# A change to a kernel

A Trainium2 kernel in Tile. Each change is traced through the code before it is run; then its result is given, and at the end why.

## The inputs

From the reference program:

~~~python
D_MODEL = 1024
BATCH = 1
SEQ = 1024
DEPTH = 1
GRID_W = 64
CTX_LEN = 256
N_HEADS = 8
N_KV_HEADS = 2
HEAD_DIM = 64
GQA_GROUP = N_HEADS // N_KV_HEADS
ATT_WIDTH = N_HEADS * HEAD_DIM
KV_WIDTH = N_KV_HEADS * HEAD_DIM
CONV_WIDTH = D_MODEL - ATT_WIDTH
CONV_GROUPS = 8
CONV_K = 3
WINDOW = 128
BLOCK = 128
ROPE_THETA = 10000.0
N_EXPERTS = 16
EC_CAPACITY_FACTOR = 2
D_EXPERT = 1024
EPS = 1e-6
IN_WIDTH = ATT_WIDTH + 2 * KV_WIDTH + 3 * CONV_WIDTH
SPLIT_POINTS = [ATT_WIDTH, ATT_WIDTH + KV_WIDTH, ATT_WIDTH + 2 * KV_WIDTH,
                ATT_WIDTH + 2 * KV_WIDTH + CONV_WIDTH, ATT_WIDTH + 2 * KV_WIDTH + 2 * CONV_WIDTH]
kernel_name = "hybrid_dit_swa_shortconv_ecmoe"
_drawn_inputs = setup_inputs
def setup_inputs(seed: int = 0) -> dict:
    key = jax.random.key(seed)
    ks = jax.random.split(key, 17)
    D = D_MODEL
    nrm = jax.random.normal
    f32 = jnp.float32
    return {
        "x": nrm(ks[0], (BATCH, SEQ, D), f32),
        "c": nrm(ks[1], (BATCH, D), f32),
        "ctx": nrm(ks[2], (BATCH, CTX_LEN, D), f32),
        "c_ctx": nrm(ks[3], (D,), f32),
        "w_ada": nrm(ks[4], (DEPTH, D, 6 * D), f32) * (0.5 * D ** -0.5),
        "b_ada": nrm(ks[5], (DEPTH, 6 * D), f32) * 0.01,
        "g_mix": 1.0 + 0.1 * nrm(ks[6], (DEPTH, D), f32),
        "w_in": nrm(ks[7], (DEPTH, D, IN_WIDTH), f32) * D ** -0.5,
        "conv_w": nrm(ks[8], (DEPTH, CONV_K, CONV_WIDTH), f32) * CONV_K ** -0.5,
        "sink": nrm(ks[9], (DEPTH, N_HEADS), f32),
        "w_out": nrm(ks[10], (DEPTH, D, D), f32) * D ** -0.5,
        "g_ffn": 1.0 + 0.1 * nrm(ks[11], (DEPTH, D), f32),
        "w_router": nrm(ks[12], (DEPTH, D, N_EXPERTS), f32) * D ** -0.5,
        "w_gate": nrm(ks[13], (DEPTH, N_EXPERTS, D, D_EXPERT), f32) * D ** -0.5,
        "w_up": nrm(ks[14], (DEPTH, N_EXPERTS, D, D_EXPERT), f32) * D ** -0.5,
        "w_down": nrm(ks[15], (DEPTH, N_EXPERTS, D_EXPERT, D), f32) * D_EXPERT ** -0.5,
        "g_final": 1.0 + 0.1 * nrm(ks[16], (D,), f32),
    }
def setup_inputs(seed=0):
    import zlib
    import numpy as np
    out = dict(_drawn_inputs(seed))
    spreads = {}
    factors = {'ctx': 3.72, 'b_ada': 4.745, 'sink': 8.0, 'g_ffn': 3.268}
    for name, (base, spread) in spreads.items():
        noise = np.random.default_rng([zlib.crc32(name.encode()), seed]).standard_normal(out[name].shape)
        drawn = base * np.exp(spread * noise) if base else spread * noise
        out[name] = __import__('jax').numpy.asarray(drawn.astype(out[name].dtype))
    for name, factor in factors.items():
        out[name] = (out[name] * factor).astype(out[name].dtype)
    return out
~~~

## The kernel

This version passes the check below. Parts that the changes do not touch are left out, as marked.

~~~python
import math
from contextlib import ExitStack
import numpy as np
import concourse.bass as bass
import concourse.tile as tile
from concourse import mybir
from concourse._compat import with_exitstack
F32 = mybir.dt.float32
F32R = mybir.dt.float32r
BF = mybir.dt.bfloat16
I32 = mybir.dt.int32
AF = mybir.ActivationFunctionType
OP = mybir.AluOpType
AX = mybir.AxisListType
ET = mybir.EngineType
D = 1024
S = 1024
CTX = 256
NH = 8
HD = 64
NE = 16
CAP = 128
EPS = 1e-6
NT = S // 128
KC = D // 128
QW = 512
# ... lines 27 to 33 stand in the diff
        self.free_list = list(range(n))
        self.count = 0
        self.names = {}
    def get(self, shape, dtype, name, slot=None):
        assert slot is not None or self.free_list, sorted(self.names.values())
        i = self.free_list.pop(0) if slot is None else slot
        self.count += 1
        self.names[i] = name
        t = self.pool.tile([128, 2048], dtype, tag=f"slot{i}", name=f"{name}_{self.count}")
        return shaped(t, shape), i
    def put(self, *slots):
        for s in slots:
            assert s not in self.free_list
            self.free_list.append(s)
            self.names.pop(s, None)
def shaped(t, shape):
    v = t[:, :math.prod(shape)]
    if len(shape) == 2:
        v = v.rearrange("p (a b) -> p a b", a=shape[0])
    elif len(shape) == 3:
        v = v.rearrange("p (a b c) -> p a b c", a=shape[0], b=shape[1])
    return v
def weave(streams):
    left = [[g, 0.0, total] for g, total in streams]
    while left:
        s = min(left, key=lambda q: q[1] / q[2])
        try:
# ... lines 61 to 66 stand in the diff
               dbg=None):
    nc = tc.nc
    consts = ctx.enter_context(tc.tile_pool(name="consts", bufs=1))
    big = ctx.enter_context(tc.tile_pool(name="big", bufs=1))
    work = ctx.enter_context(tc.tile_pool(name="work", bufs=1))
    psum = ctx.enter_context(tc.tile_pool(name="psum", bufs=1, space=bass.MemoryType.PSUM))
    dram = ctx.enter_context(tc.tile_pool(name="dram", bufs=1, space=bass.MemoryType.DRAM))
    ctx.enter_context(tc.manual_schedule(engines={ET.PE}))
    slots = Slots(big, NSLOT)
    x_t = x.rearrange("o (t p) d -> (o t) p d", p=128)
    cx_t = cx.rearrange("o (t p) d -> (o t) p d", p=128)
    out_t = out.rearrange("o (t p) d -> (o t) p d", p=128)
    wada_k = w_ada.rearrange("o (k p) f -> (o k) p f", p=128)
    win_v = w_in.rearrange("o (k p) f -> p (o k) f", p=128)
    wout_v = w_out.rearrange("o (k p) f -> p (o k) f", p=128)
# ... lines 82 to 89 stand in the diff
        return psum.tile([128, 512], F32, tag=f"C{i}", name=name)
    flip = [0]
    def p1n(name, n=2):
        flip[0] = (flip[0] + 1) % n
        return p1(flip[0], name)
    mm = nc.tensor.matmul
    def load_pair(src, i, name):
        t, s = slots.get((2, D), F32, name)
        nc.sync.dma_start(t, src.rearrange("o (t p) d -> p (o t) d", p=128)[:, 2 * i:2 * i + 2, :])
        return t, s
    ctx_tiles = load_pair(cx, 0, "cxt")
    ident = consts.tile([128, 128], F32, name="ident")
    nc.sync.dma_start(ident, ident_in)
    small = consts.tile([128, 128], F32, name="small")
    nc.sync.dma_start(small[0:8], c.rearrange("o (k p) -> (o k) p", p=128))
    nc.sync.dma_start(small[8:16], c_ctx.rearrange("(k p) -> k p", p=128))
    nc.sync.dma_start(small[16:32], b_ada[:, 0:2 * D].rearrange("o (k p) -> (o k) p", p=128))
# ... lines 107 to 109 left out
    for k in range(KC):
        t, s = slots.get((2 * D,), F32, "wa")
        nc.sync.dma_start(t, wada_k[k][:, 0:2 * D])
        wa.append((t, s))
    wkv_r, s_wkvr = slots.get((8, 256), F32, "wkvr")
    nc.sync.dma_start(wkv_r, win_v[:, :, QW:768])
    xp = [load_pair(x, i, "xt") for i in range(2)]
    ropet = work.tile([128, NT, 3, 32], F32, tag="early", name="ropet")
    nc.sync.dma_start(ropet, rope)
    ssq = consts.tile([128, 16], F32, name="ssq")
    rstd = consts.tile([128, 16], F32, name="rstd")
# ... lines 121 to 129 stand in the diff
    nc.vector.tensor_copy(smallT, ps[:, :52])
    gmixT = smallT[:, 32:40]
    convT_w = smallT[:, 40:52]
    silu_c = consts.tile([128, 16], F32, name="silu_c")
    nc.scalar.activation(silu_c, smallT[:, 0:16], AF.Silu)
    cst = consts.tile([128, 8, 4], F32R, name="cst")
    for j in range(2):
        sl = silu_c[:, 8 * j:8 * j + 8]
        nc.vector.tensor_copy(cst[:, :, 2 * j], sl)
        nc.vector.tensor_tensor(cst[:, :, 2 * j + 1], sl, cst[:, :, 2 * j].bitcast(F32), op=OP.subtract)
    def rms(t, col, junk):
# ... lines 141 to 143 left out
        nc.vector.tensor_scalar(h, ssq[:, col:col + 1], 0.5 / D, 0.5 * EPS, op0=OP.mult, op1=OP.add)
        nc.vector.tensor_scalar(ntmi[:, col:col + 1], h.bitcast(I32), 1, None, op0=OP.logical_shift_right)
        nc.vector.tensor_scalar(y.bitcast(I32), ntmi[:, col:col + 1], -1, 0x5f3759df - 0x400000 - 2 ** 31,
                                op0=OP.mult, op1=OP.add)
        for _ in range(3):
            nc.vector.tensor_scalar(a, y, y, h, op0=OP.mult, op1=OP.mult)
            nc.vector.tensor_scalar(y, a, 1.5, y, op0=OP.subtract, op1=OP.mult)
    def norm_tiles(pairs, c0):
        n = 2 * len(pairs)
        for i in range(n):
            nc.scalar.activation(w4("junk"), pairs[i // 2][0][:, i % 2], AF.Square, accum_out=ssq[:, c0 + i:c0 + i + 1])
        h, a, y = ntmp[:, 0, c0:c0 + n], ntmp[:, 1, c0:c0 + n], rstd[:, c0:c0 + n]
        nc.vector.tensor_scalar(h, ssq[:, c0:c0 + n], 0.5 / D, 0.5 * EPS, op0=OP.mult, op1=OP.add)
        nc.vector.tensor_scalar(ntmi[:, c0:c0 + n], h.bitcast(I32), 1, None, op0=OP.logical_shift_right)
        nc.vector.tensor_scalar(y.bitcast(I32), ntmi[:, c0:c0 + n], -1, 0x5f3759df - 0x400000 - 2 ** 31,
                                op0=OP.mult, op1=OP.add)
        for _ in range(3):
            nc.vector.tensor_tensor(a, y, y, op=OP.mult)
            nc.vector.tensor_tensor(a, a, h, op=OP.mult)
            nc.vector.scalar_tensor_tensor(y, a, 1.5, y, op0=OP.subtract, op1=OP.mult)
        for i in range(n):
            t = pairs[i // 2][0][:, i % 2]
            nc.vector.tensor_scalar(t, t, rstd[:, c0 + i:c0 + i + 1], None, op0=OP.mult)
    def split(name, src, shape):
        hi, s1 = slots.get(shape, F32R, name + "h")
        lo, s2 = slots.get(shape, F32R, name + "l")
        nc.scalar.copy(hi, src)
        nc.vector.tensor_tensor(lo, src, hi.bitcast(F32), op=OP.subtract)
        return hi, lo, s1, s2
    pm = [p2(0, "pm0"), p2(1, "pm1")]
    for k in range(KC):
        t, s = wa[k]
        hi, lo, s1, s2 = split("wa", t, (2 * D,))
# ... lines 177 to 206 left out
    def hT_slots(n, name):
        return [slots.get((4, n), F32R, name + a) for a in ("h", "l", "h", "l")]
    def build_hT(tiles, j, hT, k):
        n = 128 * len(tiles)
        ps = p1n("ps_xt", 3)
        for i, t in enumerate(tiles):
            nc.tensor.transpose(ps[:, i * 128:(i + 1) * 128], t[:, k * 128:(k + 1) * 128], ident)
        hf = w4("hf", (n,))
        hi, lo = hT[2 * (k // 4)][0][:, k % 4], hT[2 * (k // 4) + 1][0][:, k % 4]
        if k % 2:
            nc.scalar.activation(hf, ps[:, :n], AF.Identity, scale=mscale[:, k, j:j + 1], bias=mshift[:, k, j:j + 1])
            nc.vector.tensor_copy(hi, hf)
            nc.vector.tensor_tensor(lo, hf, hi.bitcast(F32), op=OP.subtract)
        else:
            nc.vector.tensor_scalar(hf, ps[:, :n], mscale[:, k, j:j + 1], mshift[:, k, j:j + 1],
                                    op0=OP.mult, op1=OP.add)
            nc.scalar.copy(hi, hf)
            nc.gpsimd.tensor_tensor(lo, hf, hi.bitcast(F32), op=OP.subtract)
    def hl(hT, k, tok):
        g, kk = divmod(k, 4)
        return hT[2 * g][0][:, kk, tok], hT[2 * g + 1][0][:, kk, tok]
    kcv, s_kc = slots.get((1536,), F32R, "kcv")
    KCx = kcv[:, 0:1024].rearrange("p (a b c) -> p a b c", a=2, b=2)
    VCx = kcv[:, 1024:1536].rearrange("p (a b) -> p a b", a=2)
    vx, s_vx = slots.get((8, 256), F32R, "vx")
    KX, s_kx = zip(*[slots.get((2, S), F32R, "kx") for _ in range(2)])
    wkv_h, wkv_l, skv1, skv2 = split("wkv", wkv_r, (8, 256))
    slots.put(s_wkvr)
    def proj_kv(hT, banks, k):
        for i in range(2 * len(banks)):
            hi, lo = hl(hT, k, slice(i * 128, (i + 1) * 128))
            ps = banks[i // 2][:, (i % 2) * 256:(i % 2) * 256 + 256]
# ... lines 239 to 246 stand in the diff
            nc.vector.tensor_tensor(out1[:, m].rearrange("p (h d) -> p h d", d=32), v[i].rearrange("p (h d) -> p h d", d=32),
                                    tab[:, :, 0].to_broadcast([128, 2 * n, 32]), op=OP.mult)
            nc.vector.tensor_tensor(t2[:, m].rearrange("p (h d) -> p h d", d=HD), v[i].rearrange("p (h d) -> p h d", d=HD),
                                    tab[:, 0, 1:3].rearrange("p a b -> p (a b)").unsqueeze(1).to_broadcast([128, n, HD]),
                                    op=OP.mult)
# ... lines 252 to 257 stand in the diff
            vin = v2[:, i, 128:256].rearrange("p (a c) -> p a c", a=2)
# ... lines 259 to 269 stand in the diff
        nc.scalar.copy(hi, kin)
        nc.vector.tensor_tensor(lo, kin, hi.bitcast(F32), op=OP.subtract)
        return kp
    def kv_turn(kp, kdst):
        for a in range(2):
            pk = p1n("pk", 3)
            for kv in range(2):
                for i in range(2):
                    nc.tensor.transpose(pk[:, (2 * kv + i) * 128:(2 * kv + i + 1) * 128],
                                        kp[:, a, 2 * i + kv].bitcast(F32), ident)
            nc.scalar.copy(kdst[a], pk.rearrange("p (b c) -> p b c", b=2))
    def turn_later(half, kps):
# ... lines 282 to 350 stand in the diff
        nc.vector.tensor_tensor(qs[:, :, 1, :], tv, qs[:, :, 0, :].bitcast(F32), op=OP.subtract)
        qs_of[t] = qs
    def q_turn(t):
        if t % 2 == 0:
            qT.append(slots.get((2, 8, 128), F32R, "qT"))
        qs = qs_of.pop(t)
        for g in range(2):
            pq = p1n("pq", 3)
            for h in range(4):
# ... lines 360 to 400 stand in the diff
    esum = consts.tile([128, NT, NH], F32, name="esum")
    rec = consts.tile([128, NT, NH], F32, name="rec")
    prob = {}
    def geometry(b):
        blocks = [t for t in (b - 1, b, b + 1) if 0 <= t < NT]
        return blocks, 128 * (2 + len(blocks))
    def scores(u):
        b, hp = divmod(u, 4)
# ... lines 409 to 411 left out
        sm2, s_sm = slots.get((2, 640), F32, "sm")
        for i in range(2):
            h = 2 * hp + i
            ps = p2(0, "ps_s")
            st = qT[b // 2][0][:, b % 2, h]
            for a in range(2):
                mm(ps[:, 0, 256:512], st, KCx[:, a, kv, :], start=a == 0, stop=a == 1)
# ... lines 419 to 421 left out
            src = ps.rearrange("p a b -> p (a b)")[:, 256:256 + W]
            dst = sm
            if b == 0:
                mk = maskt.rearrange("p (a b) -> p a b", a=2)[:, :, 0:256]
                dst, src = [v.rearrange("p (a b) -> p a b", a=2) for v in (sm, src)]
# ... lines 427 to 445 left out
    def values(u):
# ... lines 447 to 460 left out
        for j0 in range(0, nb, 2):
# ... lines 462 to 470 left out
            nc.scalar.copy(pth[:, 0, :n], pt[:, :n])
            nc.vector.tensor_tensor(pth[:, 1, :n], pt[:, :n], pth[:, 0, :n].bitcast(F32), op=OP.subtract)
            pending.append((pth, js))
            yield 0.22 * len(js)
            if len(pending) > 1:
                yield flush()
        slots.put(s_sm)
        while pending:
            yield flush()
        if b // 4 not in attT:
            attT[b // 4] = slots.get((4, 512), F32, "attT")
        up = work.tile([64, 2, 128], F32, tag="up", name="up")
        nc.scalar.copy(up.rearrange("p b c -> p (b c)"), po[64:128])
        pov = po.rearrange("p (b c) -> p b c", b=2)
        for par in range(2):
            dst = attT[b // 4][0][64 * par:64 * par + 64, hp, (b % 4) * 128:(b % 4 + 1) * 128]
            nc.vector.tensor_tensor(dst, pov[:64, par], up[:, par], op=OP.add)
        if b % 2 and hp == 3:
# ... lines 489 to 496 stand in the diff
                    try:
                        yield next(g)
                    except StopIteration:
                        gens.remove(g)
    cvT = {}
    conv_col = {0: CG0, 1: HV0, 2: BG0}
    conv_w_of = {}
    def conv_load(i):
# ... lines 505 to 511 stand in the diff
        nc.scalar.copy(wsp[:, 0], raw)
        nc.gpsimd.tensor_tensor(wsp[:, 1], raw, wsp[:, 0].bitcast(F32), op=OP.subtract)
        conv_w_of[i] = (wsp, s_w)
    def conv():
        st = {}
        conv_load(0)
        for i in range(12):
            f, part = divmod(i, 3)
# ... lines 520 to 527 stand in the diff
                ps = p1n("ps_cv")
                for k in range(KC):
                    hi, lo = hl(hT[half], k, slice(0, 512))
                    mm(ps, wsp[:, 0, k], hi, start=k == 0, stop=False)
                    mm(ps, wsp[:, 0, k], lo, start=False, stop=False)
                    mm(ps, wsp[:, 1, k], hi, start=False, stop=k == KC - 1)
                    yield 0.65
                tok = slice(half * 512, (half + 1) * 512)
                if part == 0:
                    nc.scalar.copy(st["cg"][:, half], ps)
                elif part == 1:
                    nc.vector.tensor_tensor(st["u"][:, 1 + half * 512:1 + (half + 1) * 512], ps, st["cg"][:, half],
                                            op=OP.mult)
                else:
                    if f // 2 not in cvT:
                        cvT[f // 2] = slots.get((2, S), F32, "cvT")
                    nc.vector.tensor_tensor(cvT[f // 2][0][:, f % 2, tok], ps, st["y"][:, tok], op=OP.mult)
            slots.put(s_w)
            if part == 1:
                y = st["cg"].rearrange("p a b -> p (a b)")
                u = st["u"]
                nc.gpsimd.tensor_scalar(y, u[:, 0:S], convT_w[:, f:f + 1], None, op0=OP.mult)
                for j in (1, 2):
                    nc.vector.scalar_tensor_tensor(y, u[:, j:j + S], convT_w[:, 4 * j + f:4 * j + f + 1], y,
                                                   op0=OP.mult, op1=OP.add)
                st["y"] = y
    weave([(attention(), 32 * 3.3 / 0.75), (conv(), 12 * 10.4)])
    slots.put(s_kc, s_vx, *s_kx)
    for r in hT:
        slots.put(*[s for _, s in r])
    def bcast_row(dst, src):
        nc.sync.dma_start(dst, src.partition_broadcast(128))
    rowsb, s_rows1 = slots.get((2, D), F32, "rowsA")
    rowsc, s_rows2 = slots.get((2, D), F32, "rowsB")
    GT1, S2, B2, GT2 = rowsb[:, 0], rowsb[:, 1], rowsc[:, 0], rowsc[:, 1]
    bcast_row(GT1, rows_d[0])
# ... lines 564 to 570 stand in the diff
    for kk in range(4):
        r, s_r = slots.get((2, D), F32, "wor")
        nc.sync.dma_start(r, wout_v[:, 2 * kk:2 * kk + 2, :])
        nc.gpsimd.tensor_tensor(r, r, GT1[:, None, :].to_broadcast([128, 2, D]), op=OP.mult)
        wo.append(split("wo", r, (2, D)))
        slots.put(s_r)
    triu = consts.tile([128, 128], BF, name="triu")
    nc.sync.dma_start(triu, triu_in)
    iota1 = consts.tile([128, 128], F32, name="iota1")
    nc.sync.dma_start(iota1, iota_in[:, 0:128])
    tokid = consts.tile([128, 1], F32, name="tokid")
    nc.sync.dma_start(tokid, iota_in[:, 128:129])
    wr = consts.tile([128, 8, NE], F32, name="wr")
    nc.sync.dma_start(wr, w_router.rearrange("o (k p) e -> p (o k) e", p=128))
    modT = work.tile([24, 128], F32, tag="sa", name="modT")
    for i, src in enumerate((rows_d[1], rows_d[2], g_ffn[0])):
        nc.sync.dma_start(modT[8 * i:8 * i + 8], src.rearrange("(k p) -> k p", p=128))
    pmod = p1(0, "pmod")
# ... lines 589 to 602 left out
    vals = work.tile([128, NT, NE, 8], BF, tag="early", name="vals")
# ... lines 604 to 610 left out
    def project(t):
# ... lines 612 to 614 left out
        for k0, src in ((0, attT[half][0][:, :, tok]), (4, cvT[0][0][:, :, t * 128:(t + 1) * 128]),
                        (6, cvT[1][0][:, :, t * 128:(t + 1) * 128])):
            n = 4 if k0 == 0 else 2
            nc.scalar.copy(ah[:, 0, k0:k0 + n], src)
            nc.vector.tensor_tensor(ah[:, 1, k0:k0 + n], src, ah[:, 0, k0:k0 + n].bitcast(F32), op=OP.subtract)
        xt = w4("xres")
        nc.sync.dma_start(xt, x_t[t])
        po = p2(t % 2, "po")
        for k in range(KC):
            hi, lo = ah[:, 0, k], ah[:, 1, k]
            wh, wl = wo[k // 2][0][:, k % 2], wo[k // 2][1][:, k % 2]
            for a, w, first, last in ((hi, wh, k == 0, False), (hi, wl, False, False), (lo, wh, False, k == KC - 1)):
                for n in range(2):
                    mm(po[:, n], a, w[:, n * 512:(n + 1) * 512], start=first, stop=last)
            yield
        slots.put(s_ah)
        for n in range(2):
            cols = slice(n * 512, (n + 1) * 512)
# ... lines 633 to 639 stand in the diff
        h2, xt = h2_of.pop(t), x2_of.pop(t)
        nc.vector.scalar_tensor_tensor(h2, xt, rstd[:, t:t + 1], S2, op0=OP.mult, op1=OP.mult)
        nc.gpsimd.tensor_tensor(h2, h2, B2, op=OP.add)
# ... lines 643 to 649 stand in the diff
                nc.tensor.transpose(ph[:, k * 128:(k + 1) * 128], xt[:, (4 * g + k) * 128:(4 * g + k + 1) * 128], ident)
            nc.scalar.copy(xT[:, g * 512:(g + 1) * 512], ph)
        finish_h2(t)
        yield
        yield
        plT = p1(0, "plT")
        for k in range(KC):
            mm(plT[:NE, :128], wr[:, k, :], xT[:, k * 128:(k + 1) * 128], start=k == 0, stop=k == KC - 1)
        lgT = work.tile([NE, 128], F32, tag="lgT", name="lgT")
        nc.vector.tensor_copy(lgT, plT[:NE, :128])
        yield
        pl = p1(0, "pl")
        nc.tensor.transpose(pl[:, :NE], lgT, ident[:NE, :NE])
        sc = work.tile([128, 4], F32, tag="sc", bufs=2, name="sc")
        a_t = aff[:, t, 0:NE]
        nc.vector.scalar_tensor_tensor(a_t, pl[:, :NE], rstd[:, t:t + 1], lbias, op0=OP.mult, op1=OP.add)
        nc.vector.tensor_reduce(sc[:, 1:2], a_t, axis=AX.X, op=OP.max, negate=True)
        nc.scalar.activation(a_t, a_t, AF.Exp, bias=sc[:, 1:2], accum_out=sc[:, 2:3])
# ... lines 668 to 706 left out
    def merge(t):
# ... lines 708 to 716 left out
        if t == NT - 1:
# ... lines 718 to 721 left out
    for e in range(NE):
        if e + 1 < NE:
            order.append(("g", e + 1))
        order.append(("d", e))
        if e + 1 < NE:
            order.append(("u", e + 1))
    wsrc = {"g": w_gate, "u": w_up, "d": w_down}
    todo = [(m, e, kk) for m, e in order for kk in range(4)]
    loaded = {}
    def pump(keep):
        while todo and len(slots.free_list) > keep:
            m, e, kk = todo.pop(0)
            t, s = slots.get((2, D), F32, "raw")
# ... lines 735 to 743 stand in the diff
        return
        yield
    for t in range(NT + 1):
        side = []
        if t:
            side.append(route(t - 1))
        if t == 4:
            side += [sort(0, 4), merges(range(4))]
        elif t == 6:
            side += [sort(4, 2), merges((4, 5))]
        elif t == 7:
            side += [sort(6, 1), merges((6,))]
        elif t == 8:
            side += [sort(7, 1), merges((7,))]
        side = steps(*side)
        if t < NT:
            for i, _ in enumerate(project(t)):
                if i >= 2:
                    next(side, None)
        for _ in side:
# ... lines 764 to 777 left out
    M = consts.tile([128, NT, 2, NE], BF, name="M")
    tb = pth_[:, 0:NE].unsqueeze(1).to_broadcast([128, NT, NE])
    nc.vector.tensor_tensor(M[:, :, 0, :], aff[:, :, 0:NE], tb, op=OP.is_gt)
    nc.vector.tensor_tensor(M[:, :, 1, :], aff[:, :, 0:NE], tb, op=OP.is_equal)
    pf = p1(1, "pf")
    pfv = pf[:, :NT * 2 * NE].rearrange("p (t a e) -> p t a e", t=NT, a=2)
    mm(pf[:, :NT * 2 * NE], triu, M.rearrange("p t a e -> p (t a e)"), start=True, stop=False)
    for t in range(NT - 1):
        mm(pfv[:, t + 1:].rearrange("p t a e -> p t (a e)"), ones_b,
           M[:, t:t + 1].rearrange("p t a e -> p t (a e)").to_broadcast([128, NT - 1 - t, 2 * NE]),
           start=False, stop=False)
    for t in range(NT):
        mm(pfv[:, :, 1, :], ones_b, M[:, t:t + 1, 0, :].to_broadcast([128, NT, NE]), start=False, stop=t == NT - 1)
    pos = work.tile([128, NT, 2, NE], F32, tag="mp", name="pos")
    nc.vector.tensor_tensor(pos, pfv, M, op=OP.mult)
    nc.vector.tensor_tensor(pos[:, :, 0, :], pos[:, :, 0, :], pos[:, :, 1, :], op=OP.add)
    idx = consts.tile([128, NE], I32, name="idx")
# ... lines 795 to 801 stand in the diff
        else:
            for t in range(NT):
                nc.gpsimd.tensor_scalar(oh[:, t], iota1, pos[:, t, 0, e:e + 1], None, op0=OP.is_equal)
        onehot[e] = oh
    def choose(e):
        oh = onehot.pop(e)
        pi = p1(0, "pi")
        for t in range(NT):
            mm(pi[:, 0:8], oh[:, t], vals[:, t, e, :], start=t == 0, stop=t == NT - 1)
        got = work.tile([128, 8], F32, tag="got", bufs=2, name="got")
        nc.vector.tensor_copy(got, pi[:, 0:8])
        nc.vector.tensor_tensor(idx[:, e:e + 1], got[:, 0:1], got[:, 1:2], op=OP.add)
        nc.vector.tensor_tensor(got[:, 2:3], got[:, 2:3], got[:, 3:4], op=OP.add)
        nc.vector.tensor_tensor(gate_w[:, e:e + 1], got[:, 2:3], got[:, 4:5], op=OP.add)
    wpairs = [[slots.free_list.pop(0) for _ in range(2)] for _ in range(3)]
    xslots = [slots.free_list.pop(0) for _ in range(3)]
    def transpose_split(src, name):
        s = xslots.pop(0)
        dst, _ = slots.get((2, 8, 128), F32R, name, slot=s)
        for g in range(2):
            ps = p1(g, name + "p")
# ... lines 823 to 829 left out
    def expert_mm(m, e, a_hl, ps):
        for kk in range(4):
            t, s = loaded.pop((m, e, kk))
            pair = wpairs.pop(0)
            wh, _ = slots.get((2, D), F32R, "wh", slot=pair[0])
            wl, _ = slots.get((2, D), F32R, "wl", slot=pair[1])
            nc.scalar.copy(wh, t)
            nc.vector.tensor_tensor(wl, t, wh.bitcast(F32), op=OP.subtract)
            slots.put(s)
            pump(0)
            for i in range(2):
                k = 2 * kk + i
                for a, w, first, last in ((a_hl[:, 0, k], wh[:, i], k == 0, False),
                                          (a_hl[:, 0, k], wl[:, i], False, False),
                                          (a_hl[:, 1, k], wh[:, i], False, k == KC - 1)):
                    for n in range(2):
                        mm(ps[n], a, w[:, n * 512:(n + 1) * 512], start=first, stop=last)
            wpairs.append(pair)
            yield
# ... lines 849 to 855 stand in the diff
    def turn_x(e):
        st[e] = {"x": transpose_split(xrow.pop(e), "xT")}
    def turn_h(e):
        st[e]["hT"] = transpose_split(st[e].pop("h"), "hTt")
    def gate_part(e):
        pg = p2(0, "pg")
        yield from expert_mm("g", e, st[e]["x"][0], [pg[:, 0], pg[:, 1]])
        h = w4("hid")
        nc.scalar.activation(h, pg.rearrange("p a b -> p (a b)"), AF.Silu)
        st[e]["h"] = h
    def up_part(e):
        xT, s_x = st[e]["x"]
        pu = p2(1, "pu")
        yield from expert_mm("u", e, xT, [pu[:, 0], pu[:, 1]])
        xslots.append(s_x)
        h = st[e]["h"]
# ... lines 872 to 874 left out
        py = [p1(2 + n, "py") for n in range(2)]
# ... lines 876 to 884 left out
    def run(gen, at=(), do=()):
        for i, _ in enumerate(gen):
# ... lines 887 to 950 left out
def kernel(**inputs):
# ... lines 952 to 958 left out
    for name, a in given:
        arrays[f"in_{name}_dram"] = a
        args.append(nc.dram_tensor(f"in_{name}_dram", a.shape, _mybir.dt.from_np(a.dtype), kind="ExternalInput").ap())
    for i, (shape, dtype) in enumerate(_OUTS):
        dt = _mybir.dt.from_np(np.dtype(dtype))
        args.append(nc.dram_tensor(f"out_{i}_dram", shape, dt, kind="ExternalOutput").ap())
# ... lines 965 to 969 left out
~~~

## The check

Each version is built for the chip and then run in the instruction-level simulator with its race detector on. The run must end, and the outputs must be finite and agree with the reference within bounds. A version can fail by a data race, a semaphore race, a deadlock, NaN or inf, wrong values, a read of memory that it has not written, or a refusal by the build. The simulator fills memory that was never written with NaN and refuses most reads of bytes that still belong to an earlier tile. Tile gives a tile its slot at its first write; tiles of one tag take their slots in the order in which the code first writes them, while other ready work may be reordered; a deadlock over slots is found when the kernel is built.

## Change 1, to the kernel above

~~~diff
--- before.py
+++ after.py
@@ -27,7 +27,7 @@
 BG0, CG0, HV0 = 768, 1280, 1792
 NEG = -1.0e30
 NSLOT = 21
-NW4 = 6
+NW4 = 3
 class Slots:
     def __init__(self, pool, n):
         self.pool = pool
@@ -61,6 +61,9 @@
             s[1] += next(s[0])
         except StopIteration:
             left.remove(s)
+def steps(*gens):
+    for g in gens:
+        yield from g
 @with_exitstack
 def tile_layer(ctx, tc, x, c, cx, c_ctx, w_ada, b_ada, g_mix, w_in, conv_w, sink, w_out, g_ffn,
                w_router, w_gate, w_up, w_down, g_final, rope, amask, ident_in, triu_in, iota_in, out,
@@ -82,8 +85,10 @@
     rows_d = dram.tile([4, D], F32, name="rows_d")
     h2_d = dram.tile([S, D], F32, name="h2_d")
     acc_d = dram.tile([S, D], F32, name="acc_d")
-    def w4(name, shape=(1024,), dtype=F32):
-        return shaped(work.tile([128, 1026 if dtype != BF else 2052], dtype, tag="w4", bufs=NW4, name=name), shape)
+    def w4(name, shape=(1024,), dtype=F32, tag="w4"):
+        return shaped(work.tile([128, 1026 if dtype != BF else 2052], dtype, tag=tag, bufs=NW4, name=name), shape)
+    def wm(name, shape=(1024,), dtype=F32):
+        return w4(name, shape, dtype, "wm")
     def p2(i, name):
         return psum.tile([128, 2, 512], F32, tag=f"P{i}", name=name)
     def p1(i, name):
@@ -121,9 +126,11 @@
     ntmp = consts.tile([128, 2, 16], F32, name="ntmp")
     ntmi = consts.tile([128, 16], I32, name="ntmi")
     ones_b = consts.tile([128, 128], BF, name="ones_b")
-    ones_f = consts.tile([128, 1], F32, name="ones_f")
     nc.vector.memset(ones_b, 1.0)
-    nc.vector.memset(ones_f, 1.0)
+    sel = consts.tile([128, 4, 4], F32, name="sel")
+    nc.vector.memset(sel, 0.0)
+    for r in range(4):
+        nc.vector.memset(sel[:, r, r:r + 1], 1.0)
     smallT = consts.tile([128, 52], F32, name="smallT")
     ps = p1n("ps_small")
     nc.tensor.transpose(ps[:, :52], small[:52], ident[:52, :52])
@@ -239,8 +246,9 @@
             mm(ps, hi, wkv_h[:, k], start=k == 0 and i % 2 == 0, stop=False, skip_group_check=True)
             mm(ps, hi, wkv_l[:, k], start=False, stop=False, skip_group_check=True)
             mm(ps, lo, wkv_h[:, k], start=False, stop=k == KC - 1 and i % 2 == 1, skip_group_check=True)
-    def rotary(v, out1, t0, nt, n):
-        t2 = w4("t2", (nt * n * HD,))
+    def rotary(v, t0, nt, n):
+        t12 = w4("t12", (2, nt * n * HD))
+        out1, t2 = t12[:, 0], t12[:, 1]
         for i in range(nt):
             m = slice(i * n * HD, (i + 1) * n * HD)
             tab = ropet[:, t0 + i:t0 + i + 1]
@@ -252,6 +260,7 @@
         o, t = [q.rearrange("p (h d) -> p h d", d=HD) for q in (out1, t2)]
         nc.gpsimd.tensor_tensor(o[:, :, 0:32], o[:, :, 0:32], t[:, :, 32:64], op=OP.add)
         nc.gpsimd.tensor_tensor(o[:, :, 32:64], o[:, :, 32:64], t[:, :, 0:32], op=OP.add)
+        return out1
     def kv_post(bank, vdst, t0):
         v2 = bank.rearrange("p (t c) -> p t c", t=2)
         for i in range(2):
@@ -259,11 +268,11 @@
             vd = vdst[:, i].rearrange("p (a b c) -> p a b c", a=2, b=2)
             nc.scalar.copy(vd[:, :, 0], vin)
             nc.vector.tensor_tensor(vd[:, :, 1], vin, vd[:, :, 0].bitcast(F32), op=OP.subtract)
-        k1 = w4("k1", (256,))
         if t0 is None:
+            k1 = w4("k1", (256,))
             nc.vector.tensor_copy(k1.rearrange("p (t c) -> p t c", t=2), v2[:, :, 0:128])
         else:
-            rotary([v2[:, i, 0:128] for i in range(2)], k1, t0, 2, 2)
+            k1 = rotary([v2[:, i, 0:128] for i in range(2)], t0, 2, 2)
         kp = w4("kp", (2, 4, 128), F32R)
         kin = k1.rearrange("p (a b) -> p a b", a=4)[:, :, None, :].to_broadcast([128, 4, 2, HD])
         hi, lo = [kp[:, a].rearrange("p a (b c) -> p a b c", b=2) for a in range(2)]
@@ -282,69 +291,114 @@
         for i, kp in enumerate(kps):
             t = 4 * half + 2 * i
             kv_turn(kp, [KX[a][:, :, t * 128:(t + 2) * 128] for a in range(2)])
-    LAG = 2
+    LAG = 3
     hcT = hT_slots(256, "hcT")
     hT = [hT_slots(512, "hT")]
-    cbank = p1(3, "ps_ckv")
-    bank0 = p2(0, "ps_kv0")
-    todo_b = [([ctx_tiles[0][:, i] for i in range(2)], 1, hcT, k) for k in range(KC)]
-    todo_b += [([xp[i // 2][0][:, i % 2] for i in range(4)], 0, hT[0], k) for k in range(KC)]
-    todo_k = [(hcT, [cbank], k) for k in range(KC)] + [(hT[0], [bank0[:, 0], bank0[:, 1]], k) for k in range(KC)]
-    for i in range(2 * KC + LAG):
-        if i < 2 * KC:
-            build_hT(*todo_b[i])
-        if i >= LAG:
-            proj_kv(*todo_k[i - LAG])
+    bank0, bank1 = p2(0, "ps_kv0"), p2(1, "ps_kv1")
+    banks = [[p1(3, "ps_ckv")]] + [[b[:, 0], b[:, 1]] for b in (bank0, bank1)]
+    feeds = [([ctx_tiles[0][:, i] for i in range(2)], 1, hcT), ([xp[i // 2][0][:, i % 2] for i in range(4)], 0, hT[0])]
+    wq = []
+    def wq_split(i):
+        g, j = divmod(i, 2)
+        if j == 0:
+            wq.append([slots.get((4, 512), F32R, "wq" + a) for a in "hl"])
+        hi, lo, src = [v[:, 2 * j:2 * j + 2] for v in (wq[g][0][0], wq[g][1][0], wqr[g][0])]
+        nc.scalar.copy(hi, src)
+        nc.vector.tensor_tensor(lo, src, hi.bitcast(F32), op=OP.subtract)
+        if j == 1:
+            slots.put(wqr[g][1])
+    wqr, kps = [], {}
+    def kv_stream():
+      for i in range(3 * KC + LAG):
+        n, k = divmod(i, KC)
+        if n < 3:
+            build_hT(*feeds[n], k)
+        m, k = divmod(i - LAG, KC)
+        if m >= 0:
+            proj_kv(feeds[m][2], banks[m], k)
+        yield 1.74 if n else 0.9
+        if i == KC - 1:
+            norm_tiles(xp[2:], 4)
+        if i == KC + 1:
+            slots.put(ctx_tiles[1])
         if i == KC + LAG:
-            slots.put(ctx_tiles[1], *[s for _, s in hcT])
-            kpc = kv_post(cbank, VCx, None)
-        if i == KC + LAG + 3:
-            kv_turn(kpc, [KCx[:, a] for a in range(2)])
-    slots.put(xp[0][1], xp[1][1])
-    norm_tiles(xp[2:], 4)
-    kps0 = [kv_post(bank0[:, i], vx[:, 2 * i:2 * i + 2], 2 * i) for i in range(2)]
+            slots.put(*[s for _, s in hcT])
+            kps[2] = kv_post(banks[0][0], VCx, None)
+            hT.append(hT_slots(512, "hT"))
+            feeds.append(([xp[2 + i // 2][0][:, i % 2] for i in range(4)], 0, hT[1]))
+            for g in range(2):
+                r, s_ = slots.get((4, 512), F32, "wqr")
+                nc.sync.dma_start(r, win_v[:, 4 * g:4 * g + 4, 0:QW])
+                wqr.append((r, s_))
+        if i == KC + LAG + 4:
+            kv_turn(kps[2], [KCx[:, a] for a in range(2)])
+        if i == 2 * KC:
+            slots.put(xp[0][1], xp[1][1])
+        if i == 2 * KC + LAG:
+            kps[0] = [kv_post(banks[1][i], vx[:, 2 * i:2 * i + 2], 2 * i) for i in range(2)]
+        if i == 2 * KC + LAG + 4:
+            turn_later(0, kps[0])
+        if i in (2 * KC + 1, 2 * KC + 4):
+            wq_split((i - 2 * KC) // 3)
+        if i == 3 * KC:
+            slots.put(xp[2][1], xp[3][1])
+            wq_split(2)
+            wq_split(3)
+      slots.put(skv1, skv2)
+      kps[1] = [kv_post(banks[2][i], vx[:, 4 + 2 * i:6 + 2 * i], 4 + 2 * i) for i in range(2)]
     maskt = work.tile([128, 768], BF, tag="mp", name="maskt")
     nc.sync.dma_start(maskt, amask)
-    wq = []
-    for g in range(2):
-        r, s_ = slots.get((4, 512), F32, "wqr")
-        nc.sync.dma_start(r, win_v[:, 4 * g:4 * g + 4, 0:QW])
-        wq.append(split("wq", r, (4, 512)))
-        slots.put(s_)
-    mod_acc = {}
-    def mod_row(r):
-        acc = w4("acc")
+    mrows = p2(0, "mrows")
+    def mod_row(r, acc):
         for k in range(KC):
-            wt = w4("wmod")
+            wt = wm("wmod")
             nc.sync.dma_start(wt, wada_k[k][:, (2 + r) * D:(3 + r) * D])
-            if k == 0:
+            if r % 2:
+                dst = wt if k else acc
+                nc.scalar.activation(dst, wt, AF.Copy, scale=silu_c[:, k:k + 1])
+                if k:
+                    nc.gpsimd.tensor_tensor(acc, acc, wt, op=OP.add)
+            elif k == 0:
                 nc.vector.tensor_scalar(acc, wt, silu_c[:, 0:1], None, op0=OP.mult)
             else:
                 nc.vector.scalar_tensor_tensor(acc, wt, silu_c[:, k:k + 1], acc, op0=OP.mult, op1=OP.add)
-        mod_acc[r] = acc
-    def mod_sum(r):
-        acc = mod_acc.pop(r)
-        brow = w4("brow")
-        nc.sync.dma_start(brow[0:1], b_ada[:, (2 + r) * D:(3 + r) * D])
-        pr = p2(int(r == 3), "pr")
-        for n in range(2):
-            mm(pr[:1, n], ones_f, acc[:, n * 512:(n + 1) * 512], start=True, stop=True)
-        nc.vector.tensor_tensor(brow[0:1], pr[:1].rearrange("p a b -> p (a b)"), brow[0:1], op=OP.add)
-        nc.sync.dma_start(rows_d[r:r + 1, :], brow[0:1])
+            yield 1
+    def mod_stream():
+        yield 16
+        accs = []
+        def sums(j):
+            for r in (2 * j, 2 * j + 1):
+                for n in range(2):
+                    mm(mrows[:4, n], sel[:, r], accs[j][0][:, r % 2, n * 512:(n + 1) * 512], start=r == 0, stop=r == 3)
+            slots.put(accs[j][1])
+        for j in range(2):
+            accs.append(slots.get((2, D), F32, "acc"))
+            g = [mod_row(2 * j + i, accs[j][0][:, i]) for i in range(2)]
+            for k in range(KC):
+                for q in g:
+                    yield next(q)
+                if j == 1 and k == 2:
+                    sums(0)
+        bias = w4("bias")
+        nc.sync.dma_start(bias[0:4], b_ada[:, 2 * D:6 * D].rearrange("o (r f) -> (o r) f", r=4))
+        yield 3
+        yield 3
+        sums(1)
+        nc.vector.tensor_tensor(bias[0:4], mrows[:4].rearrange("p a b -> p (a b)"), bias[0:4], op=OP.add)
+        nc.sync.dma_start(rows_d, bias[0:4])
     qT = []
     qs_of = {}
     def q_proj(t):
         half, i = divmod(t, 4)
-        ps = p1(3, "ps_q")
+        ps = p2(1, "ps_q")[:, 0] if t % 2 else p1(3, "ps_q")
         for k in range(KC):
             hi, lo = hl(hT[half], k, slice(i * 128, (i + 1) * 128))
             g, kk = divmod(k, 4)
-            mm(ps, hi, wq[g][0][:, kk], start=k == 0, stop=False)
-            mm(ps, hi, wq[g][1][:, kk], start=False, stop=False)
-            mm(ps, lo, wq[g][0][:, kk], start=False, stop=k == KC - 1)
+            mm(ps, hi, wq[g][0][0][:, kk], start=k == 0, stop=False)
+            mm(ps, hi, wq[g][1][0][:, kk], start=False, stop=False)
+            mm(ps, lo, wq[g][0][0][:, kk], start=False, stop=k == KC - 1)
             yield 0.65
-        t1 = w4("t1", (512,))
-        rotary([ps], t1, t, 1, 8)
+        t1 = rotary([ps], t, 1, 8)
         qs = w4("qs", (8, 2, HD), F32R)
         tv = t1.rearrange("p (h d) -> p h d", d=HD)
         nc.scalar.copy(qs[:, :, 0, :], tv)
@@ -360,41 +414,20 @@
                 nc.tensor.transpose(pq[:, h * 128:(h + 1) * 128],
                                     qs[:, 4 * g + h].rearrange("p a b -> p (a b)").bitcast(F32), ident)
             nc.scalar.copy(qT[-1][0][:, t % 2, 4 * g:4 * g + 4].rearrange("p a b -> p (a b)"), pq)
-    def q_stream(ts):
-        for t in ts:
-            if t % 2 == 0:
-                mod_row(t // 2)
+    def q_stream():
+        for t in range(NT):
             for i, c in enumerate(q_proj(t)):
                 yield c
                 if t and i == 5:
                     q_turn(t - 1)
                     yield 0.9
-            if t in (3, 5, 7):
-                mod_sum((t - 3) // 2)
-    hT.append(hT_slots(512, "hT"))
-    bank1 = p2(1, "ps_kv1")
-    def second_half():
-        for k in range(KC + LAG):
-            if k < KC:
-                build_hT([xp[2 + i // 2][0][:, i % 2] for i in range(4)], 0, hT[1], k)
-                yield 0.45
-            if k == KC:
-                slots.put(xp[2][1], xp[3][1])
-            if k == 4:
-                turn_later(0, kps0)
-                yield 0.9
-            if k >= LAG:
-                proj_kv(hT[1], [bank1[:, 0], bank1[:, 1]], k - LAG)
-                yield 1.3
-    weave([(second_half(), 15.0), (q_stream(range(4)), 24.5)])
-    slots.put(skv1, skv2)
-    kps1 = [kv_post(bank1[:, i], vx[:, 4 + 2 * i:6 + 2 * i], 4 + 2 * i) for i in range(2)]
-    weave([(q_stream(range(4, 6)), 1.0)])
-    turn_later(1, kps1)
-    weave([(q_stream(range(6, 8)), 1.0)])
-    q_turn(NT - 1)
+                if t == 0 and i == 5:
+                    turn_later(1, kps[1])
+                    yield 1.8
+        q_turn(NT - 1)
+    weave([(steps(kv_stream(), q_stream()), 95.0), (mod_stream(), 54.0)])
     for r in wq:
-        slots.put(r[2], r[3])
+        slots.put(r[0][1], r[1][1])
     attT = {}
     negm = consts.tile([128, NT, NH], F32, name="negm")
     mx = consts.tile([128, NT, NH], F32, name="mx")
@@ -489,8 +522,6 @@
             slots.put(qT[b // 2][1])
     def attention():
         for u in range(4 * NT + 1):
-            if u == 2:
-                mod_sum(3)
             gens = ([scores(u)] if u < 4 * NT else []) + ([values(u - 1)] if u else [])
             while gens:
                 for g in list(gens):
@@ -505,7 +536,7 @@
         if i >= 12:
             return
         f, part = divmod(i, 3)
-        raw = w4("wcr", (8, 128))
+        raw = wm("wcr", (8, 128))
         c0 = conv_col[part] + f * 128
         nc.sync.dma_start(raw, win_v[:, :, c0:c0 + 128])
         wsp, s_w = slots.get((2, 8, 128), F32R, "wcs")
@@ -520,8 +551,8 @@
             conv_load(i + 1)
             wsp, s_w = conv_w_of.pop(i)
             if part == 0:
-                st["cg"] = w4("cg", (2, 512))
-                st["u"] = w4("u", (S + 2,))
+                st["cg"] = wm("cg", (2, 512))
+                st["u"] = wm("u", (S + 2,))
                 nc.vector.memset(st["u"][:, 0:1], 0.0)
                 nc.vector.memset(st["u"][:, S + 1:S + 2], 0.0)
             for half in range(2):
@@ -564,7 +595,7 @@
     bcast_row(B2, rows_d[1])
     bcast_row(S2, rows_d[2])
     bcast_row(GT2, rows_d[3])
-    gf = w4("gf")
+    gf = wm("gf")
     bcast_row(gf, g_ffn[0])
     nc.vector.scalar_tensor_tensor(S2, S2, 1.0, gf, op0=OP.add, op1=OP.mult)
     wo = []
@@ -633,7 +664,7 @@
             nc.vector.tensor_tensor(xt[:, cols], po[:, n], xt[:, cols], op=OP.add)
         x2_of[t] = xt
         nc.sync.dma_start(acc_d[t * 128:(t + 1) * 128, :], xt)
-        h2 = w4("h2")
+        h2 = wm("h2")
         rms(xt, t, h2)
         h2_of[t] = h2
     def finish_h2(t):
@@ -643,7 +674,7 @@
         nc.sync.dma_start(h2_d[t * 128:(t + 1) * 128, :], h2)
     def route(t):
         xt = x2_of[t]
-        xT = w4("x2T")
+        xT = wm("x2T")
         for g in range(2):
             ph = p1(2 + g, "ph")
             for k in range(4):
@@ -735,9 +766,6 @@
             nc.sync.dma_start(t, wsrc[m][0, e, kk * 256:(kk + 1) * 256, :].rearrange("(k p) f -> p k f", p=128))
             loaded[m, e, kk] = (t, s)
     pump(2)
-    def steps(*gens):
-        for g in gens:
-            yield from g
     def merges(ts):
         for t in ts:
             merge(t)
@@ -795,7 +823,7 @@
     gate_w = consts.tile([128, NE], F32, name="gate_w")
     onehot = {}
     def choose_mask(e):
-        oh = w4("oh", (1024,), BF).rearrange("p (a b) -> p a b", a=NT)
+        oh = wm("oh", (1024,), BF).rearrange("p (a b) -> p a b", a=NT)
         if e < 2:
             nc.vector.tensor_tensor(oh, iota1[:, None, :].to_broadcast([128, NT, 128]),
                                     pos[:, :, 0, e].unsqueeze(2).to_broadcast([128, NT, 128]), op=OP.is_equal)
@@ -849,7 +877,7 @@
     st = {}
     xrow = {}
     def gather(e):
-        xr = w4("xr")
+        xr = wm("xr")
         nc.gpsimd.indirect_dma_start(out=xr, out_offset=None, in_=h2_d[:, :],
                                      in_offset=bass.IndirectOffsetOnAxis(ap=idx[:, e:e + 1], axis=0))
         xrow[e] = xr
~~~

### Trace

1. Hunks in order.
- `NW4` goes from 6 to 3: tags `w4` and the new `wm` get three slots each.
- `steps` moves to module level.
- `w4` gains `tag`; `wm` is added.
- `ones_f` is replaced by `sel` [128,4,4].
- `rotary` holds `out1` and `t2` in one `w4` tile `t12`; `kv_post` takes `k1` from it.
- `kv_stream` merges context, half 0 and half 1, `LAG = 3`; PSUM tags C3, P0, P1; `wq_split`; slot puts move.
- `mrows = p2(0, "mrows")`; `mod_row` and `mod_stream` are generators; `bias`, `rows_d`.
- `q_proj` alternates P1 and C3; `q_stream`; one `weave`.
- `mod_sum(3)` is removed; `wcr`, `cg`, `u`, `gf`, `h2`, `x2T`, `oh`, `xr` move to `wm`.

2. Space. Two tags of 3 × 4104 B equal the old 6 × 4104 B. `t12` is 2×512 = 1024 or 2×256 = 512 elements, inside 1026. No growth worth summing.

3. Weave timing, needed for everything below. The main total is 95, the mod total 54. Main step i=0 yields 0.9; mod then yields 16 (ratio 0.296). Main runs until it passes 0.296×95 = 28.15. After i=7 it stands at 7.2, and after i=7+m at 7.2+1.74m. That gives 28.08 at i=19 (ratio 0.2956, still lower) and 29.82 at i=20. The tail of a step, after its `yield`, runs on the next resume, so the tail of i=19 has run when mod resumes and takes `acc` j=0.

4. `feeds` index. `feeds[2]` is first needed at i=16 and is appended in the tail of i=11. `proj_kv` with m=2 runs i=19..26; the loop ends at i=26. Closed.

5. Does P0 collide? `bank0` is written i=11..18 and read by `kv_post` in the tail of i=19. `mrows` is first written in `sums(0)`, at mod value 16+16+6 = 38, ratio 0.70, main about 66.9, inside `q_stream`. P0 has no other user until `scores`. `q_proj` uses P1 for odd t: `bank1` is read by `kps[1]` before t=0. `bank0` is released long before; closed.

6. `mrows` accumulation. `start=r == 0` is set for n=0 and n=1, which are separate banks. Output partitions 0..3 lie in quadrant 0. r=1..3 accumulate on the same columns. The Trainium skill (PSUM) states that a first matmul covering that bank clears the bits, and none other touches P0 between `sums(0)` and `sums(1)`. `sel[:, r]` is [128,4] with column r set to one, so row r receives the partition sum of acc r. `bias[0:4]` adds `b_ada` rows in the same order. Values match the old `mod_sum`. In odd rows `activation(wt, wt, Copy, scale=silu_c[:, k:k+1])` is in place in SBUF and the GpSimd add has SBUF operands only. Whether the builder accepts a pointer scale with `Copy` is not shown; the Trainium skill does not say it is refused.

7. `w4` with three slots in `kv_stream`. A live `kp` holds one slot until `kv_turn` on PE, and PE order is fixed by `manual_schedule(engines={ET.PE})`.
- Tail i=11: `k1` (dies once `kp` is written), `kp` (held to the tail of i=15). `hf` tiles for i=12..15 rotate in two slots. Closed.
- Tail i=19: t12a, kpa, t12b, kpb. t12a dies when kpa is written, so kpb finds a slot. kpa and kpb are held to `turn_later(0)` in the tail of i=23. One slot remains for `hf` at i=20..23. Each `hf` is read by DVE, ACT or Pool only, which need no later PE instruction, so the single slot recycles. This holds if any free slot of the tag may be taken. Under strict rotation, hf(21) would want kpa's slot, while PE's transposes for i=22, 23 precede the turn: `ps_xt` rotates C0..C2, builds 21, 22, 23 each take a bank whose earlier reader is done, PE reaches `kv_turn`, and `pk` then wants the bank of build 21, read by hf(21), which waits on kpa. That would be a cycle; the passing code ran with six slots and never met it.

8. `w4` in `q_stream`. `kps[1]` holds two slots until t=0, i=5, before t12(0). Then t12(0), qs(0); `q_turn(0)` at t=1, i=5 frees qs(0) before t12(1). At most two live. `bias` is taken at mod value 48, ratio 0.889, main about 84.4, and is held until `sums(1)` is read. Main totals 7.2+33.06+1.8+41.6+6.3 = 89.96. `bias` coexists with qs(6) or t12(7), qs(7): t12(7) and qs(7) plus `bias` make three, with qs(6) freed at i=5. It fits.

9. `wm` in `conv`. List the tiles in code order with three slots.
- raw0, raw1, cg0, u0: raw0 dies after its split, so u0 gets a slot.
- i=1 loads raw2 while cg0 and u0 live; raw1 is dead; fits. u0 dies after the taps at the end of i=1.
- i=2 loads raw3; cg0 (as `y`) lives to the end of i=2.
- i=3: raw4, cg1, u1. Under free-pool allocation cg0 is dead; fits.
Under strict rotation the sequence raw0(0), raw1(1), cg0(2), u0(0), raw2(1), raw3(2) has raw3 waiting for cg0, which dies after i=2's matmuls using raw2 only; no cycle. Then raw4(0), cg1(1), u1(2), raw5(0), raw6(1) after cg1: fine. Closed either way.

10. Big slots, 21 in all. At loop start: ctx 1, xp 4 (`xp[2:]` is loaded in lines left out), kcv, vx, KX×2 = 4, wkv 2, hcT 4, hT[0] 4: 19. Tail i=9 frees ctx: 18. Tail i=11 frees 4, takes 4 and 2: 20. Tail i=16 frees 2: 18. `wq_split(0)` at i=17 takes 2: 20. acc0 after step 20: 21. The tail of i=20 calls `wq_split(4 // 3 = 1)` and frees wqr0: 20. Tail i=24 frees 2, takes 2, frees 1: 19. Then skv: 17. qT adds 4, acc1 adds 1: acc1 at mod 32 (main 56.3, t=2, qT 2): 20; acc0 is freed at main 66.9. Times: q starts at 40.26; t=0 ends 47.26, then 6.1 each; `q_turn(4)` falls at about 75, after the free; `q_turn(2)` at about 63.4 gives qT 2 only then. Peak: 17+acc1+4 = 22? `q_turn(6)` falls at t=7, i=5: 47.26+36.6+3.9 = 87.76, ratio 0.924. Mod at 48 yields 3 when main passes 84.4 (51, ratio 0.944), so `sums(1)` and the put of acc1 come after main passes 89.7. Recount of the 17: kcv, vx, KX 4, hT 8, wq 4 = 16, plus acc0 = 17. With acc0 freed: 16+acc1+4 qT = 21. It just fits, provided the left-out lines hold no further slot.

11. Later `wm` use. `h2(t)` lives until `finish_h2(t)` in `route(t)`, with `x2T(t)` and h2(t+1): three at most. The order of `oh` and `xr` allocation and some of the expert-phase `w4` users lie in left-out lines, as does that of `values`.

12. Weighing. No data fault is shown; slot counts fit exactly. The risks are slot deadlocks: kpa and kpb pinning two of three `w4` slots across i=20..23, closed only by `turn_later(0, kps[0])` with free-pool allocation, and the unseen attention and expert phases. In attention `pth` no longer competes with conv tiles. A pass is forecast, with deadlock at build next.

Verdict before the run: it passes the check (chance of passing: 57 in 100).

### Result

The version passed the check.

## Why change 1 passed

A near version deadlocked:

~~~text
DeadlockException: Deadlock detected!
Tile vals_4102 (needed by I-4103, InstMemset from kernel.py::620) is waiting for a slot of tag 'early' of pool 'work' (bufs=1); all of that tag's slots are held by ropet_106.
Tile wor_114_4048 (needed by I-4049, InstDMACopy from kernel.py::589) is waiting for a slot of tag 'slot18' of pool 'big' (bufs=1); all of that tag's slots are held by kcv_32_309.
Tile ps_kv0_327 (needed by I-498, InstMatmult from kernel.py::239) is waiting for a slot of tag 'P0' of pool 'psum' (bufs=1); all of that tag's slots are held by ps_kv0_326.
[cut]
~~~

From that version to this one (the hunks that bear on the fault; 22 others are left out):

~~~diff
--- before.py
+++ after.py
@@ -286,5 +295,6 @@
     hcT = hT_slots(256, "hcT")
     hT = [hT_slots(512, "hT")]
-    banks = [[p1(3, "ps_ckv")], [p2(0, "ps_kv0")[:, i] for i in range(2)]]
+    bank0, bank1 = p2(0, "ps_kv0"), p2(1, "ps_kv1")
+    banks = [[p1(3, "ps_ckv")]] + [[b[:, 0], b[:, 1]] for b in (bank0, bank1)]
     feeds = [([ctx_tiles[0][:, i] for i in range(2)], 1, hcT), ([xp[i // 2][0][:, i % 2] for i in range(4)], 0, hT[0])]
     wq = []
@@ -312,8 +324,7 @@
         if i == KC + LAG:
             slots.put(*[s for _, s in hcT])
-            kpc = kv_post(banks[0][0], VCx, None)
+            kps[2] = kv_post(banks[0][0], VCx, None)
             hT.append(hT_slots(512, "hT"))
             feeds.append(([xp[2 + i // 2][0][:, i % 2] for i in range(4)], 0, hT[1]))
-            banks.append([p2(1, "ps_kv1")[:, i] for i in range(2)])
             for g in range(2):
                 r, s_ = slots.get((4, 512), F32, "wqr")
~~~

The place most exposed was PSUM tag P0. The `psum` pool has `bufs=1`, so the tag has one slot, and by the check's rule a tile takes that slot at its first write. `proj_kv` writes both entries of `banks[1]` on every k, so both must be views of one tile. `bank0, bank1 = p2(0, "ps_kv0"), p2(1, "ps_kv1")` makes one tile per tag, and `[b[:, 0], b[:, 1]]` slices it. The original passing kernel likewise had a single `bank0 = p2(0, "ps_kv0")`.

The near version wrote `[p2(0, "ps_kv0")[:, i] for i in range(2)]`, which makes two P0 tiles. The message names them: `ps_kv0_327`, needed by matmul I-498, waits for the slot held by `ps_kv0_326`. At k=0, i=0 and 1 write the first tile and i=2 needs the second. The first is released only after its matmuls for k=1..7 and `kv_post`. Those matmuls stand behind I-498, since PE order is fixed by `manual_schedule(engines={ET.PE})`. The waits of `vals_4102` and `wor_114_4048` are likely downstream. `banks.append([p2(1, "ps_kv1")[:, i] ...])` has the same form on P1; the printed message does not show it.

The next P0 tile, `mrows`, is first written in `sums(0)`, after `kps[0]` has read `bank0`. The chip: not run.

The trace in hindsight. Steps 5, 7 and 10 decided it, but no step noted that `bank0` is a single `p2` call.

Step 7: "hf(21) would want kpa's slot" is false. Rotation gives t12a 0, kpa 1, t12b 2, kpb 0, so hf(20) would want it, and build 23 would block on build 20's bank.

Step 9: the order "cg0(2), u0(0)" is false. The `memset` writes `u` before `nc.scalar.copy` writes `cg`, so u0 takes its slot ahead of cg0, and under rotation raw3 would follow u0, which is dead by i=2. The step's closing stands.

Step 10: "qT 2): 20" is false. At main 56.3 one qT is taken, so the count is 19. The peak of 21 holds.

The pass settles free-slot reuse in `w4`, the build's acceptance of `Copy` with a pointer scale, and the slot count. Steps 10 (`xp[2:]`), 11 and 12 (`pth`) rested on left-out lines.

To carry over. When a change builds a list of PSUM views for interleaved accumulation, count the `tile()` calls per tag against `bufs`. A call inside a comprehension makes one tile per trip, and with one slot and PE order fixed by `manual_schedule` the second tile waits on matmuls queued behind its own.
